# A change to a kernel

A Trainium2 kernel in Tile. Each change is traced through the code before it is run; then its result is given, and at the end why.

## The inputs

From the reference program:

~~~python
D_MODEL = 1024
BATCH = 1
SEQ = 1024
DEPTH = 1
N_Q_HEADS = 8
N_KV_HEADS = 2
HEAD_DIM = 64
WINDOW = 128
ATTN_BLOCK = WINDOW
ROPE_THETA = 10000.0
MLSTM_HEADS = 4
MLSTM_HEAD_DIM = 128
MLSTM_CHUNK = 64
CONV_WIDTH = 4
D_FF = -(-8 * D_MODEL // (3 * 256)) * 256
NORM_EPS = 1e-6
ATTN_Q_WIDTH = N_Q_HEADS * HEAD_DIM
ATTN_KV_WIDTH = N_KV_HEADS * HEAD_DIM
MLSTM_WIDTH = MLSTM_HEADS * MLSTM_HEAD_DIM
IN_SPLIT_SIZES = (ATTN_Q_WIDTH, ATTN_KV_WIDTH, ATTN_KV_WIDTH,
                  MLSTM_WIDTH, MLSTM_WIDTH, MLSTM_WIDTH, MLSTM_WIDTH,
                  MLSTM_HEADS, MLSTM_HEADS, D_MODEL, D_MODEL)
IN_WIDTH = sum(IN_SPLIT_SIZES)
RET_HEADS = 8
DSA_HEADS = 8
RET_WIDTH = RET_HEADS * HEAD_DIM
DSA_WIDTH = DSA_HEADS * HEAD_DIM
MIX_WIDTH = RET_WIDTH + DSA_WIDTH
IDX_HEADS = 8
IDX_DIM = 64
TOPK_MAX = 256
RET_CHUNK = 128
Q_BLOCK = 128
D_FF_2 = 2816
CONV_WIDTH_2 = 3
EPS = 1e-6
_drawn_inputs = setup_inputs
def setup_inputs(seed=0):
    out = dict(first_inputs(seed))
    for name, value in second_inputs(seed + 1).items():
        if name != "x":
            out[name + "_2"] = value
    return out
def setup_inputs(seed=0):
    import zlib
    import numpy as np
    out = dict(_drawn_inputs(seed))
    spreads = {}
    factors = {'conv_b': 8.0,
     'attn_sinks': 7.722,
     'mix_norm_post_2': 4.027,
     'ffn_norm_pre_2': 3.753,
     'ffn_norm_post_2': 5.511,
     'conv_b_2': 7.57}
    for name, (base, spread) in spreads.items():
        noise = np.random.default_rng([zlib.crc32(name.encode()), seed]).standard_normal(out[name].shape)
        drawn = base * np.exp(spread * noise) if base else spread * noise
        out[name] = __import__('jax').numpy.asarray(drawn.astype(out[name].dtype))
    for name, factor in factors.items():
        out[name] = (out[name] * factor).astype(out[name].dtype)
    return out
~~~

## The kernel

This version passes the check below. Parts that the changes do not touch are left out, as marked.

~~~python
import itertools
import math
from contextlib import ExitStack
import numpy as np
import concourse.bass as bass
from concourse import mybir
F32 = mybir.dt.float32
F32R = mybir.dt.float32r
BF16 = mybir.dt.bfloat16
I32 = mybir.dt.int32
AF = mybir.ActivationFunctionType
ALU = mybir.AluOpType
AX = mybir.AxisListType
P = 128
S = 1024
D = 1024
NT = S // P
KT = D // P
NF = 22
EPS = 1e-6
HALF = 512
# ... lines 22 to 26 left out
C_NORMW = C_CONVB + 8
C_GPREM = C_NORMW + 4
NCOLS = C_GPREM + 8
# ... lines 30 to 42 left out
def pipeline(n, stages):
    for step in range(n + len(stages) - 1):
        for k in reversed(range(len(stages))):
            if stages[k] and 0 <= step - k < n:
                stages[k](step - k)
class Steps:
    def __init__(self):
        self.now, self.due, self.quota = 0, {}, 0.0
    def at(self, lag, fn, early=False):
        self.due.setdefault((self.now + lag, early), []).append(fn)
    def run(self, early=False):
        for fn in self.due.pop((self.now, early), []):
            fn()
class Builder:
    def __init__(self, tc, I, out, dbg=None):
        self.tc, self.nc, self.I, self.out, self.dbg = tc, tc.nc, I, out, dbg or {}
    def pool(self, es, name, bufs=1, space=None):
        kw = dict(name=name, bufs=bufs, reuse_waits="tile")
        if space is not None:
            kw["space"] = space
        return es.enter_context(self.tc.tile_pool(**kw))
    def setup(self, es):
        nc = self.nc
        self.split_engine = nc.vector
        self.big = self.pool(es, "big", 3)
        self.wp = self.pool(es, "wp")
        self.cp = self.pool(es, "cp")
        self.rows = self.pool(es, "rows", 3)
        self.psp = es.enter_context(self.tc.tile_pool(name="psp", bufs=8, space=bass.MemoryType.PSUM))
        self.dram = es.enter_context(self.tc.tile_pool(name="dram", bufs=1, space=bass.MemoryType.DRAM))
        self.ident = self.cp.tile([P, P], F32, name="ident")
        nc.sync.dma_start(self.ident, self.I["ident"])
        self.cols = self.cp.tile([P, NCOLS], F32, name="cols")
        nc.sync.dma_start(self.cols, self.I["cols"])
        self.shift_f = self.cp.tile([P, KT], F32, name="shift_f")
        self.ones = self.cp.tile([P, P], F32, name="ones")
        nc.vector.memset(self.ones, 1.0)
        self.ccol = self.cp.tile([P, KT], F32, name="ccol")
# ... lines 81 to 86 stand in the diff
        return self.psp.tile([P, 512], F32, tag="pd", bufs=4, name="pd")
    def bigtile(self, shape, dt):
        return self.big.tile(shape, dt, tag="big", name="big")
    def weights(self, src, n=2048, dst=None):
        nc = self.nc
        raw = self.wp.tile([P, n], F32, tag="raw", bufs=1, name="raw")
        nc.sync.dma_start(raw, src)
        hi = dst([P, n]) if dst else self.wp.tile([P, n], F32R, tag="whi", bufs=2, name="whi")
        nc.scalar.activation(hi, raw, AF.Copy)
        lo = dst([P, n]) if dst else self.wp.tile([P, n], F32R, tag="wlo", bufs=2, name="wlo")
        self.split_engine.tensor_tensor(out=lo, in0=raw, in1=hi.bitcast(F32), op=ALU.subtract)
        return hi, lo
    def mm3(self, ps, lh, ll, rh, rl, start, stop):
        mm = self.nc.tensor.matmul
        mm(ps, lh, rh, start=start, stop=False)
        mm(ps, lh, rl, start=False, stop=False)
        mm(ps, ll, rh, start=False, stop=stop)
    def row(self, src):
        t = self.rows.tile([P, D], F32, tag="row", name="row")
        self.nc.sync.dma_start(t, src.partition_broadcast(P))
        return t
    def rstd(self, pool, ssum, n, width, eps=EPS):
        nc = self.nc
        v = pool.tile([P, width], F32, tag="rs_v", bufs=8, name="rs_v")
        nc.vector.tensor_scalar(v, ssum, 1.0 / n, eps, op0=ALU.mult, op1=ALU.add)
        r = pool.tile([P, width], F32, tag="rs_r", bufs=8, name="rs_r")
        nc.gpsimd.tensor_tensor(out=r, in0=v, in1=self.mhalf[:, :width], op=ALU.pow)
        return r
    def norm_rows(self, pool, x, xn, arow):
        nc = self.nc
        junk = pool.tile([P, D], BF16, tag="junk", bufs=1, name="junk")
        ss = pool.tile([P, 1], F32, tag="ss", bufs=8, name="ss")
        nc.scalar.activation(junk, x, AF.Square, accum_out=ss)
        r = self.rstd(pool, ss, D, 1)
        nc.vector.scalar_tensor_tensor(xn, x, r, arow, op0=ALU.mult, op1=ALU.mult)
    def transpose_split(self, x, c0, tbl, big, kt0, nkt, shift=None):
        nc = self.nc
        for g in range(0, nkt, 4):
# ... lines 125 to 128 left out
            src = ps[:, : n * P].rearrange("p (k t) -> p k t", k=n)
            hi = big[:, 0, kt0 + g : kt0 + g + n, tbl * P : (tbl + 1) * P]
# ... lines 131 to 139 left out
    def out_proj(self, pool, bigs, unit0, x_src, x_dst, grow, arow, shift, w0):
# ... lines 141 to 144 left out
        def part(u, w, tb):
# ... lines 146 to 148 left out
            junk = pool.tile([P, D], BF16, tag="junk", bufs=1, name="junk")
            nc.scalar.activation(junk[:, :256], ps[:, :256], AF.Square, accum_out=sss[:, tb, u : u + 1])
        def finish(tb):
            xin = pool.tile([P, D], F32, tag="xin", bufs=2, name="xin")
            nc.sync.dma_start(xin, x_src[tb * P : (tb + 1) * P, :])
            ss = pool.tile([P, 1], F32, tag="ss1", bufs=8, name="ss1")
# ... lines 155 to 159 left out
        def turn(tb):
            if tb % 4 == 0:
                nxt.append(self.bigtile([P, 2, KT, HALF], F32R))
            self.transpose_split(mix[:, tb, :], 0, tb % 4, nxt[-1], 0, KT, shift)
# ... lines 164 to 173 left out
    def ffn(self, pool, bigs, unit_gu, unit_dn, conv, x_src, x_dst, grow, arow):
        nc = self.nc
        acc = None
        nxt = []
        if True:
# ... lines 179 to 181 left out
            def gate_up(f):
                wh, wl = self.weights(self.I["wu"][unit_gu + f], dst=hid_tile if f == 0 else None)
# ... lines 184 to 186 left out
                for h in range(2):
# ... lines 188 to 195 left out
                    if conv:
                        cs = []
                        for j in range(2):
# ... lines 199 to 201 left out
                            raw = pool.tile([P, 2 + HALF], F32, tag=f"raw{j}", bufs=2, name="craw")
# ... lines 203 to 221 left out
            def down(gs):
                nonlocal acc
                ws = [self.weights(self.I["wu"][unit_dn + g]) for g in gs]
                if acc is None:
                    acc = self.bigtile([P, NT, D], F32)
                for tb in range(NT):
                    tok = slice(tb * P, (tb + 1) * P)
# ... lines 229 to 245 left out
            def finish(tb):
                a = acc[:, tb, :]
                if arow is None:
                    if tb == 0:
                        nxt.append(self.bigtile([P, NT, D], F32))
                    xin = nxt[0][:, tb, :]
                else:
                    xin = pool.tile([P, D], F32, tag="xin", bufs=2, name="xin")
                nc.sync.dma_start(xin, x_src[tb * P : (tb + 1) * P, :])
                ss = pool.tile([P, 1], F32, tag="ss1", bufs=8, name="ss1")
                junk = pool.tile([P, D], BF16, tag="junk", bufs=1, name="junk")
                nc.scalar.activation(junk, a, AF.Square, accum_out=ss)
                r = self.rstd(pool, ss, D, 1)
                (nc.vector if tb == NT - 1 else nc.gpsimd).tensor_tensor(out=a, in0=a, in1=grow, op=ALU.mult)
                nc.vector.scalar_tensor_tensor(xin, a, r, xin, op0=ALU.mult, op1=ALU.add)
                nc.sync.dma_start(x_dst[tb * P : (tb + 1) * P, :], xin)
                if arow is not None:
                    self.norm_rows(pool, xin, a, arow)
            def turn(tb):
                if tb % 4 == 0:
                    nxt.append(self.bigtile([P, 2, KT, HALF], F32R))
                self.transpose_split(acc[:, tb, :], 0, tb % 4, nxt[-1], 0, KT)
# ... lines 268 to 274 left out
                    gate_up(ready)
                    ready += 1
                if ready < NF and len(groups) == NF // 2 or ready < NF - 3:
                    gate_up(ready)
                    ready += 1
                down(gs)
            if arow is not None:
# ... lines 282 to 296 stand in the diff
        g = (R_GPOSTM, None, R_GPREF, R_GPOSTF)[j]
        c0 = D * (2 + j)
        acc = tile()
        nc.gpsimd.memset(acc, 0.0)
        nc.sync.dma_start(acc[0:1, :], self.I["b_ada"][:, c0 : c0 + D])
        raws = []
        for k in range(KT + 1):
            if k < KT:
                raws.append(tile())
                nc.sync.dma_start(raws[k], self.I["w_ada"][k * P : (k + 1) * P, c0 : c0 + D])
            if k:
                nc.vector.scalar_tensor_tensor(acc, raws[k - 1], self.ccol[:, k - 1 : k], acc, op0=ALU.mult, op1=ALU.add)
                yield
        if g is None:
            ps = self.pd()
            for k in range(KT):
                nc.tensor.matmul(ps[:, k : k + 1], acc[:, k * P : (k + 1) * P], self.ones[:, 0:1], start=True, stop=True)
            nc.scalar.activation(self.shift_f, ps[:, :KT], AF.Copy)
            return
        gv = tile()
        nc.sync.dma_start(gv[0:1, :], self.I["rowvecs"][g : g + 1, :])
        for c in range(2):
            cs = slice(c * 512, (c + 1) * 512)
            ps = self.pd()
            nc.tensor.matmul(ps, self.ones, acc[:, cs], start=True, stop=True)
# ... lines 322 to 372 stand in the diff
        for k in range(KT):
            w = slice(k * n, (k + 1) * n)
            self.mm3(ps[:, :n], big[:, 0, k, tok], big[:, 1, k, tok], wh[:, w], wl[:, w], k == 0, k == KT - 1)
        return ps
    def feat_major(self, bigs, h, wh, wl, j, n=256):
        ps = self.pd()
        for k in range(KT):
# ... lines 380 to 396 stand in the diff
            steps.at(lag, lambda i=i: piece(i), early=True)
        return w
    def t1k(self, name):
        return self.mx.tile([P, 256], F32, tag="t1k", bufs=self.rings[0], name=name)
    def t2k(self, name, dt=F32):
        return self.mx.tile([P, 512], dt, tag="t2k", bufs=self.rings[1], name=name)
    def rotate(self, src, heads, tb):
# ... lines 404 to 407 left out
        sv, av, bv = (x.rearrange("p (h d) -> p h d", d=64) for x in (src, a, b))
        nc.vector.tensor_tensor(out=av, in0=sv, in1=cos[:, None, :].to_broadcast([P, heads, 64]), op=ALU.mult)
        for o, i in ((0, 32), (32, 0)):
            nc.vector.tensor_tensor(
                out=bv[:, :, o : o + 32], in0=sv[:, :, i : i + 32],
                in1=sin[:, None, o : o + 32].to_broadcast([P, heads, 32]), op=ALU.mult)
        nc.gpsimd.tensor_tensor(out=a, in0=a, in1=b, op=ALU.add)
        return a
    def split_keys(self, k, st):
        nc = self.nc
        v = st.rearrange("p (h v e d) -> p h v e d", h=2, v=2, e=2)
        for h in range(2):
# ... lines 420 to 428 stand in the diff
            nc.scalar.activation(
                dst[:, :, tb * P : (tb + 1) * P], ps[:, h * 256 : (h + 1) * 256].rearrange("p (v t) -> p v t", t=P), AF.Copy)
    def split_heads(self, src):
        nc = self.nc
        st = self.t2k("qs", F32R)
        v = st.rearrange("p (h v d) -> p h v d", h=4, v=2)
        sv = src.rearrange("p (h d) -> p h d", d=64)
        nc.scalar.activation(v[:, :, 0, :], sv, AF.Copy)
        nc.gpsimd.tensor_tensor(out=v[:, :, 1, :], in0=sv, in1=v[:, :, 0, :].bitcast(F32), op=ALU.subtract)
        return st
    def stack_heads(self, st, dst):
        nc = self.nc
        ps = self.ps()
# ... lines 442 to 455 stand in the diff
            out=r, in0=pos[:, :, None].to_broadcast([P, NT, 32]), in1=inv[:, None, :].to_broadcast([P, NT, 32]), op=ALU.mult)
        for scale in (4096.0, 1.0):
            nc.vector.tensor_scalar(k, r, 1.0 / (2 * math.pi * scale), MAGIC, op0=ALU.mult, op1=ALU.add)
            nc.vector.tensor_scalar(k, k, MAGIC, None, op0=ALU.subtract)
            for piece in TWO_PI:
                nc.vector.scalar_tensor_tensor(r, k, -piece * scale, r, op0=ALU.mult, op1=ALU.add)
        cs = self.rows.tile([P, 2, NT, 64], F32, tag="row", name="cs1")
        cos, sin = cs[:, 0], cs[:, 1]
        lim = 3.1415925
        c = tmp.tile([P, NT, 32], F32, name="rc")
        nc.vector.tensor_scalar(c, r, math.pi / 2, None, op0=ALU.add)
        nc.vector.tensor_scalar(k, c, math.pi, -2 * math.pi, op0=ALU.is_gt, op1=ALU.mult)
        nc.vector.tensor_add(c, c, k)
        for t in (r, c):
            nc.vector.tensor_scalar(t, t, lim, -lim, op0=ALU.min, op1=ALU.max)
        nc.scalar.activation(sin[:, :, 32:64], r, AF.Sin)
        nc.scalar.activation(cos[:, :, 0:32], c, AF.Sin)
        nc.vector.tensor_copy(cos[:, :, 32:64], cos[:, :, 0:32])
        nc.vector.tensor_scalar(sin[:, :, 0:32], sin[:, :, 32:64], -1.0, None, op0=ALU.mult)
        self.cos, self.sin = cos, sin
    def swa_keys(self, steps, kt, va, gates):
        nc = self.nc
        def project(tb, ps):
            k = self.rotate(ps[:, :128], 2, tb)
            nc.scalar.activation(va[:, tb, :], ps[:, 128:256], AF.Copy)
# ... lines 481 to 487 stand in the diff
        sink, nsink = self.sinks[:, g * 4 : (g + 1) * 4], self.nsinks[:, g * 4 : (g + 1) * 4]
        def project(tb, ps):
            q = self.rotate(ps[:, :256], 4, tb)
            nk = 2 if tb else 1
            n = nk * P
            it = {}
            def split():
                it["q"] = self.split_heads(q)
            def turn():
                it["qt"] = self.t2k("qt", F32R)
                self.stack_heads(it["q"], it["qt"])
            def scores():
                keys = slice((tb + 1 - nk) * P, (tb + 1) * P)
# ... lines 501 to 503 left out
                for a in range(2):
                    s = self.t2k("sws")
                    it["s"].append(s)
                    ps = self.ps()
                    for j in range(2):
                        for v in range(2):
                            nc.tensor.matmul(ps[:, j * n : (j + 1) * n], it["qt"][:, (2 * a + j) * P : (2 * a + j + 1) * P],
                                             kt[:, g, v, keys], start=v == 0, stop=v == 1)
# ... lines 512 to 517 left out
                es = self.mx.tile([P, 4], F32, tag="sw_es", bufs=3, name="sw_es")
# ... lines 519 to 540 left out
            def scale():
                den = it["den"]
                nc.vector.reciprocal(den, den)
                y = it["yn"] = self.t1k("y")
                nc.vector.tensor_tensor(
                    out=y.rearrange("p (h d) -> p h d", d=64), in0=it["y"][:, :256].rearrange("p (h d) -> p h d", d=64),
                    in1=den[:, :, None].to_broadcast([P, 4, 64]), op=ALU.mult)
# ... lines 548 to 576 left out
        nc.scalar.activation(e, e, AF.Exp, scale=-1.0)
# ... lines 578 to 583 left out
        nc.scalar.activation(e, e, AF.Ln, bias=1.0)
# ... lines 585 to 627 left out
        ps = self.ps()
# ... lines 629 to 634 left out
        big = self.bigtile([P, 8 * S], F32)
# ... lines 636 to 655 left out
        st = {"qk": qk, "tho": tho}
# ... lines 657 to 664 left out
    def mlstm_pair(self, steps, pool, p, st):
# ... lines 666 to 738 left out
        def finish(h, c):
# ... lines 740 to 748 left out
            def turn():
                for j in range(2):
                    nc.tensor.transpose(pys[j][:, c * P : (c + 1) * P], y[:, j * P : (j + 1) * P], self.ident)
                if c == 3:
                    for j in range(2):
                        yt = self.t2k("lnt")
                        hd = 2 * p + j
                        nc.vector.tensor_scalar(yt, pys[j], self.cols[:, C_NORMW + hd : C_NORMW + hd + 1], 0.5, op0=ALU.mult, op1=ALU.mult)
                        nc.sync.dma_start(self.ym[:, hd, h * HALF : (h + 1) * HALF], yt)
# ... lines 758 to 769 left out
        self.nc.scalar.activation(tg, ps, AF.Tanh, scale=0.5)
        self.nc.sync.dma_start(dst[:, 2 * u + j, h * HALF : (h + 1) * HALF], tg)
    def merge_load(self, dst, src, k):
        nc = self.nc
        raw = self.rows.tile([P, S], F32, tag="row", name="yraw")
# ... lines 775 to 777 left out
    def merge_unit(self, steps, out, u):
        nc = self.nc
        ts = {}
        def fetch(j, h):
            f, tok = 2 * u + j, slice(h * HALF, (h + 1) * HALF)
            ts[j, h] = []
            for b in range(2):
                tg = self.mx.tile([P, HALF], F32, tag=f"mtg{b}", bufs=3 - b, name="mtg")
                nc.sync.dma_start(tg, (self.tga, self.tgm)[b][:, f, tok])
                ts[j, h].append(tg)
        def part(j, h, b, ps):
# ... lines 789 to 792 left out
            if b == 0:
                if (j, h) != (1, 1):
                    steps.at(1, lambda: fetch(j + (h == 1), 1 - h), early=True)
                return
            f = 2 * u + j
            def add():
                nc.gpsimd.tensor_tensor(out=sm, in0=sm, in1=tg, op=ALU.add)
            def split():
                hi = out[h][:, 0, f, :]
                nc.scalar.activation(hi, sm, AF.Copy, scale=0.5)
                nc.vector.scalar_tensor_tensor(out[h][:, 1, f, :], sm, 0.5, hi.bitcast(F32), op0=ALU.mult, op1=ALU.subtract)
# ... lines 804 to 810 stand in the diff
        self.ym = self.dram.tile([P, 4, S], F32, name="ym_d")
        self.tga = self.dram.tile([P, KT, S], F32, name="tga_d")
        self.tgm = self.dram.tile([P, KT, S], F32, name="tgm_d")
# ... lines 814 to 820 stand in the diff
        bg = []
        def tick(body, pace=1.0):
            steps.run(early=True)
            steps.quota += pace
            while steps.quota >= 1:
                steps.quota -= 1
                if bg and next(bg[0], bg) is bg:
                    bg.pop(0)
            body()
            steps.run()
            steps.now += 1
# ... lines 832 to 848 stand in the diff
                    part = self.merge_unit(steps, out, u)
                    for j in range(2):
                        for h in range(2):
                            for b in range(2):
                                def body():
                                    ps = self.pd()
                                    tok = slice(h * HALF, (h + 1) * HALF)
                                    for k in range(4):
                                        c = slice(b * 1024 + k * 256 + j * P, b * 1024 + k * 256 + (j + 1) * P)
# ... lines 858 to 868 stand in the diff
                    else:
                        if u == 3:
                            p = int(name[4])
                            st, conv, values, ogate = self.mlstm_units(lambda: self.mls, p)
                        fn = values if u == 2 else ogate
                    for tb in range(NT):
                        tick(lambda: fn(tb, self.tok_major(bigs, tb, *w, n)), pace)
                else:
                    if name[:4] == "pair":
                        fn, pace = (lambda j, h, ps: conv(u, j, h, ps)), 0.38
                    else:
                        if u == 0:
                            self.mlstm_pair(steps, self.mls, p, st)
                        if (name, u) == ("gm", 3):
                            assert not bg
                            es2.close()
                            self.mx, self.rings = self.pool(es2, "mg"), (0, 2)
                            ys = [self.bigtile([P, 2, 4, S], F32R), self.mx.tile([P, 2, 4, S], F32R, name="ysplit")]
                            for k in range(4):
                                steps.at(k, lambda k=k: self.merge_load(ys[0], self.ya, k))
                                steps.at(4 + k, lambda k=k: self.merge_load(ys[1], self.ym, k))
                            out = [self.bigtile([P, 2, KT, HALF], F32R) for _ in range(2)]
                        fn, pace = (lambda j, h, ps: self.branch_gate((self.tga, self.tgm)[p], u, j, h, ps)), 0.38
                    for j in range(2):
                        for h in range(2):
                            ps = self.pd()
                            for half in range(2):
                                def body():
                                    for k in range(4 * half, 4 * half + 4):
                                        c = slice(k * 256 + j * P, k * 256 + (j + 1) * P)
                                        self.mm3(ps, w[0][:, c], w[1][:, c], bigs[h][:, 0, k, :], bigs[h][:, 1, k, :], k == 0, k == KT - 1)
                                    if half:
                                        fn(j, h, ps)
                                tick(body, pace)
                if (name, u) == ("pair0", 3):
                    es2.close()
                    self.mx, self.rings = self.pool(es2, "mls"), (3, 10)
                    self.mls = self.mx
                    bg += [self.ada_rest(j) for j in range(4)]
                w = w2
            while bg:
                if next(bg[0], bg) is bg:
                    bg.pop(0)
            while steps.due:
# ... lines 913 to 938 stand in the diff
        nc.sync.dma_start(cs, I["cossin2"])
        self.cos, self.sin = cs[:, 0], cs[:, 1]
        self.causal = pool.tile([P, P], F32, name="causal")
        nc.sync.dma_start(self.causal, I["causal"])
        self.upper = pool.tile([P, P], F32, name="upper")
        nc.sync.dma_start(self.upper, I["upper"])
        self.rtab = pool.tile([P, 16], F32, name="rtab")
        nc.sync.dma_start(self.rtab, I["rtab"])
    @staticmethod
    def chunks(n):
        return [(0, n)] if n <= 512 else [(0, n // 2), (n // 2, n // 2)]
    def index_unit(self, steps, kit):
        nc = self.nc
        def project(tb, ps):
            nc.scalar.activation(self.wabs[:, tb, :], ps[:, 128:136], AF.Abs, scale=(8 * 64) ** -0.5)
            nc.scalar.activation(self.wsgn[:, tb, :], ps[:, 128:136], AF.Sign)
            nc.scalar.activation(self.av[:, tb, :], ps[:, 136:200], AF.Copy)
# ... lines 956 to 962 stand in the diff
        def project(tb, ps):
            q = self.rotate(ps[:, :256], 4, tb)
            qt = next(qring)
            n = (tb + 1) * P
            box = []
            def scores(h):
                hd = 4 * u + h
                rl = self.rows.tile([P, S], F32, tag="row", name="rl")
                for c0, cn in self.chunks(n):
                    ps = self.pd()
                    for v in range(2):
                        nc.tensor.matmul(ps[:, :cn], qt[:, h * P : (h + 1) * P], kit[:, v, c0 : c0 + cn], start=v == 0, stop=v == 1)
                    nc.scalar.activation(rl[:, c0 : c0 + cn], ps[:, :cn], AF.Relu, scale=self.wabs[:, tb, hd : hd + 1])
# ... lines 976 to 983 left out
            steps.at(1, lambda: box.append(self.split_heads(q)), early=True)
            steps.at(2, lambda: self.stack_heads(box[0], qt), early=True)
# ... lines 986 to 988 left out
    def top_k(self, isc):
# ... lines 990 to 999 left out
        for i, tb in enumerate(tbs):
# ... lines 1001 to 1003 left out
        def count(f, i, op, out):
            w = (tbs[i] + 1) * P
            junk = self.mx.tile([P, S], BF16, tag="tk_junk", bufs=1, name="tk_junk")
            nc.vector.tensor_scalar(junk[:, :w], isc[tbs[i]], f[:, i : i + 1], 0.0, op0=op, op1=ALU.add, accum_out=out[:, i : i + 1])
        def signs(f, i):
            w = (tbs[i] + 1) * P
            junk = self.mx.tile([P, S], BF16, tag="tk_junka", bufs=1, name="tk_junka")
# ... lines 1011 to 1038 left out
        lo, hi, up = (tile(k, I32) for k in ("lo", "hi", "up"))
        lo, hi, ua = lo[:, a0:], hi[:, a0:], up[:, a0:]
        nc.vector.tensor_scalar(lo, ta, 0xFFFF, None, op0=ALU.bitwise_and)
        nc.vector.tensor_scalar(lo, lo, 1.0, None, op0=ALU.add)
        nc.vector.tensor_scalar(hi, ta, 16, 0xFFFF, op0=ALU.logical_shift_right, op1=ALU.bitwise_and)
# ... lines 1044 to 1046 left out
        nc.vector.scalar_tensor_tensor(ua, hi, 16, lo, op0=ALU.logical_shift_left, op1=ALU.bitwise_or)
# ... lines 1048 to 1060 left out
        for i, tb in reversed(list(enumerate(tbs))):
# ... lines 1062 to 1080 left out
        big = self.bigtile([P, 8 * S], F32)
# ... lines 1082 to 1088 left out
        def turn(v, dst, tb):
            ps = self.ps()
            for j in range(2):
                nc.tensor.transpose(ps[:, j * P : (j + 1) * P], v[:, j * P : (j + 1) * P], self.ident)
            nc.scalar.activation(dst[:, :, tb * P : (tb + 1) * P], ps[:, :256].rearrange("p (j t) -> p j t", j=2), AF.Copy)
# ... lines 1094 to 1180 left out
        for i, tb in enumerate((NT - 1 - k, k)):
# ... lines 1182 to 1187 left out
        pos, dens = {}, {}
        def start():
            for tb in tbs:
                pos[tb] = self.psp.tile([P, 512], F32, tag="py", bufs=1, name="py") if tb == tbs[0] else self.pd()
# ... lines 1192 to 1214 left out
        def turn(s, pts):
            for c, c0 in enumerate(range(0, NT + 1, 4)):
                m = min(4, NT + 1 - c0)
                ps = self.ps()
                for b in range(m):
                    nc.tensor.transpose(ps[:, b * P : (b + 1) * P], s[:, (c0 + b) * P : (c0 + b + 1) * P], self.ident)
                pt = self.t2k("dpt")
                if c == 1:
                    nc.vector.tensor_copy(pt[:, : m * P], ps[:, : m * P])
                else:
                    nc.scalar.activation(pt[:, : m * P], ps[:, : m * P], AF.Copy)
                pts.append(pt)
# ... lines 1227 to 1244 left out
    def block2_mixer(self, bigs):
        nc = self.nc
        ET = mybir.EngineType
        self.ret = self.dram.tile([P, 4, S], F32, name="ret_d")
        self.aq = self.dram.tile([S, 512], F32, name="aq_d")
        wu = lambda name, g=0: self.I["wu"][UNITS[name] + g]
        with ExitStack() as es:
# ... lines 1252 to 1263 left out
            self.kat = pool.tile([P, 2, S], F32R, name="kat")
# ... lines 1265 to 1271 left out
            kit = xb[:, 0 : 2 * S].rearrange("p (v s) -> p v s", v=2)
# ... lines 1273 to 1279 left out
            for i, (name, g) in enumerate(units):
                tbs = range(2 if name == "iq" else 0, NT)
                m = len(tbs)
                if name == "kx":
                    fn = self.index_unit(steps, kit)
                elif name == "iq":
                    fn = self.index_scores(steps, g, kit, qring, isc)
                elif name == "aq":
                    fn = self.sparse_queries(g)
                else:
                    if name == "rq":
                        ret = self.retention_units(steps, g)
                    fn = ret[name]
                nxt = units[i + 1] if i + 1 < len(units) else ("wout2", 0)
                w2 = self.weights_later(steps, wu(*nxt), range(m - 4, m))
# ... lines 1295 to 1316 left out
            def ret_part(i, eng):
                h, kt = divmod(i, 4)
                raw = self.rows.tile([P, HALF], F32, tag="row", name="rraw")
                nc.sync.dma_start(raw, self.ret[:, kt, h * HALF : (h + 1) * HALF])
                hi = out[h][:, 0, kt, :]
                nc.scalar.activation(hi, raw, AF.Copy)
                eng.tensor_tensor(out=out[h][:, 1, kt, :], in0=raw, in1=hi.bitcast(F32), op=ALU.subtract)
            for k in range(NT // 2):
                head = self.sparse_pair(steps, k, qts, sring, isc, out)
                for h in range(8):
                    if h == 1 and k < NT // 2 - 1:
                        nxt = load(k + 1, 0)
                    if (k, h) == (0, 2):
                        w2 = self.weights_later(steps, wu("wout2", 1), range(4, 8))
                    steps.run(early=True)
                    head(h)
                    steps.run()
                    if k and h in (3, 5):
                        ret_part(2 * k - 2 + h // 5, nc.gpsimd)
                    steps.now += 1
# ... lines 1337 to 1339 left out
            while steps.due:
                steps.run(early=True)
                steps.run()
                steps.now += 1
        return out, (w, w2)
    def run(self):
        I = self.I
        vec = lambda i: self.row(I["rowvecs"][i : i + 1, :])
        mod = lambda i: self.row(self.modrow[i : i + 1, :])
        with ExitStack() as es:
            self.setup(es)
# ... lines 1351 to 1358 stand in the diff
                bigs = self.ffn(pool, bigs, UNITS["gu"], UNITS["dn"], False, x1, x2, mod(3), vec(R_MPRE2))
            bigs, w0 = self.block2_mixer(bigs)
            with ExitStack() as es2:
                pool = self.pool(es2, "of2")
                bigs = self.out_proj(pool, bigs, UNITS["wout2"], x2, x3, vec(R_MPOST2), vec(R_FPRE2), None, w0)
                self.ffn(pool, bigs, UNITS["gu2"], UNITS["dn2"], True, x3, self.out, vec(R_FPOST2), None)
INV_FREQ = (np.float64(10000.0) ** (-np.arange(32) / 32.0)).astype(np.float32)
def _unit(w, cols):
    w = w[:, cols]
    return np.ascontiguousarray(w.reshape(-1, P, w.shape[1]).transpose(1, 0, 2)).reshape(P, -1)
def _pairs(w, n, width=256):
    return [_unit(w, slice(i * width, (i + 1) * width)) for i in range(n)]
def _gate_up(g, u):
    return [_unit(np.concatenate([g[:, i * P : (i + 1) * P], u[:, i * P : (i + 1) * P]], 1), slice(None)) for i in range(NF)]
def _down(w):
    return [_unit(w[i * 256 : (i + 1) * 256], slice(None)) for i in range(NF // 2)]
def _unit_table():
    t, n = {}, 0
    for name, count in (("qa", 2), ("pair0", 4), ("pair1", 4), ("ga", 4), ("gm", 4), ("br", 4), ("wout", 4), ("gu", NF),
# ... lines 1378 to 1382 left out
UNITS = _unit_table()
def host_arrays(inp):
# ... lines 1385 to 1401 left out
    w2 = a["w_in_2"][0]
# ... lines 1403 to 1430 left out
    sel = np.zeros((36, 4, P), f)
    for h in range(4):
        sel[h, h] = sel[32 + h, h] = 1
# ... lines 1434 to 1443 left out
    pos = np.arange(P)[:, None]
# ... lines 1445 to 1465 left out
~~~

## The check

Each version is built for the chip and then run in the instruction-level simulator with its race detector on. The run must end, and the outputs must be finite and agree with the reference within bounds. A version can fail by a data race, a semaphore race, a deadlock, NaN or inf, wrong values, a read of memory that it has not written, or a refusal by the build. The simulator fills memory that was never written with NaN and refuses most reads of bytes that still belong to an earlier tile. Tile gives a tile its slot at its first write; tiles of one tag take their slots in the order in which the code first writes them, while other ready work may be reordered; a deadlock over slots is found when the kernel is built.

## Change 1, to the kernel above

~~~diff
--- before.py
+++ after.py
@@ -81,6 +81,8 @@
         nc.sync.dma_start(self.ccol, self.I["c"])
         self.mhalf = self.cp.tile([P, 8], F32, name="mhalf")
         nc.vector.memset(self.mhalf, -0.5)
+        self.zeros = self.cp.tile([P, 8], F32, name="zeros")
+        nc.vector.memset(self.zeros, 0.0)
     def ps(self):
         return self.psp.tile([P, 512], F32, tag="pa", bufs=3, name="pa")
     def pd(self):
@@ -282,15 +284,6 @@
                 turn(NT - 2)
                 turn(NT - 1)
         return nxt
-    def ada_part(self, acc, stage, c0):
-        nc = self.nc
-        n = acc.shape[1]
-        nc.gpsimd.memset(acc, 0.0)
-        nc.sync.dma_start(acc[0:1, :], self.I["b_ada"][:, c0 : c0 + n])
-        for k in range(KT):
-            raw = stage(k)
-            nc.sync.dma_start(raw, self.I["w_ada"][k * P : (k + 1) * P, c0 : c0 + n])
-            nc.vector.scalar_tensor_tensor(acc, raw, self.ccol[:, k : k + 1], acc, op0=ALU.mult, op1=ALU.add)
     def ada_rest(self, j):
         nc = self.nc
         tile = lambda: self.rows.tile([P, D], F32, tag="row", name="row")
@@ -322,51 +315,65 @@
             nc.vector.scalar_tensor_tensor(acc[0:1, cs], ps[0:1, :], 1.0 if j == 2 else 0.0, gv[0:1, cs], op0=ALU.add, op1=ALU.mult)
             yield
         nc.sync.dma_start(self.modrow[j : j + 1, :], acc[0:1, :])
-    def first_norm(self):
-        nc = self.nc
-        bigs = []
+    def first_norm(self, pool, gp):
+        nc, I = self.nc, self.I
         xt = self.bigtile([P, KT, S], F32)
         stg = [self.bigtile([P, 4, 2048], F32) for _ in range(2)]
-        with ExitStack() as es:
-            pool = self.pool(es, "n1")
-            acc = pool.tile([P, 2048], F32, name="ada_acc")
-            ss = pool.tile([P, NT], F32, name="n1_ss")
-            xs = []
-            for tb in range(NT):
-                xin = pool.tile([P, D], F32, tag="xin", bufs=4, name="xin")
-                nc.sync.dma_start(xin, self.I["x"][tb * P : (tb + 1) * P, :])
-                xs.append(xin)
-            self.ada_part(acc, lambda k: stg[k // 4][:, k % 4, :], 0)
-            def stat(tb):
-                junk = pool.tile([P, D], BF16, tag="junk", bufs=1, name="junk")
-                nc.scalar.activation(junk, xs[tb], AF.Square, accum_out=ss[:, tb : tb + 1])
-                r = self.rstd(pool, ss[:, tb : tb + 1], D, 1)
-                nc.scalar.activation(xs[tb], xs[tb], AF.Copy, scale=r)
-            def turn(tb):
-                for g in range(2):
-                    ps = self.ps()
-                    for k in range(4):
-                        kt = g * 4 + k
-                        nc.tensor.transpose(ps[:, k * P : (k + 1) * P], xs[tb][:, kt * P : (kt + 1) * P], self.ident)
-                    nc.scalar.activation(xt[:, g * 4 : g * 4 + 4, tb * P : (tb + 1) * P], ps.rearrange("p (k t) -> p k t", k=4), AF.Copy)
-            pipeline(NT, [stat, turn])
-            ps = self.pd()
-            for j in range(2 * KT):
-                nc.tensor.matmul(ps[:, j : j + 1], acc[:, j * P : (j + 1) * P], self.ones[:, 0:1], start=True, stop=True)
-            ab = pool.tile([P, 2, KT], F32, name="n1_ab")
-            nc.scalar.activation(ab[:, 1, :], ps[:, 0:KT], AF.Copy)
-            nc.vector.scalar_tensor_tensor(ab[:, 0, :], ps[:, KT : 2 * KT], 1.0, self.cols[:, C_GPREM : C_GPREM + KT], op0=ALU.add, op1=ALU.mult)
-            for h in range(2):
-                big = self.bigtile([P, 2, KT, HALF], F32R)
-                bigs.append(big)
-                for k in range(KT):
-                    src = xt[:, k, h * HALF : (h + 1) * HALF]
-                    nc.vector.tensor_scalar(src, src, ab[:, 0, k : k + 1], ab[:, 1, k : k + 1], op0=ALU.mult, op1=ALU.add)
-                    hi = big[:, 0, k, :]
-                    nc.scalar.activation(hi, src, AF.Copy)
-                    eng = nc.gpsimd if k % 3 == 2 else nc.vector
-                    eng.tensor_tensor(out=big[:, 1, k, :], in0=src, in1=hi.bitcast(F32), op=ALU.subtract)
-        return bigs
+        acc = pool.tile([P, 2048], F32, name="ada_acc")
+        ss = pool.tile([P, NT], F32, name="n1_ss")
+        eps = pool.tile([P, 1], F32, name="n1_eps")
+        nc.gpsimd.memset(eps, EPS)
+        nc.gpsimd.memset(acc, 0.0)
+        xs = []
+        ada = lambda k: nc.sync.dma_start(stg[k // 4][:, k % 4, :], I["w_ada"][k * P : (k + 1) * P, 0:2048])
+        for tb in range(NT):
+            xin = pool.tile([P, D], F32, tag="xin", bufs=6, name="xin")
+            nc.sync.dma_start(xin, I["x"][tb * P : (tb + 1) * P, :])
+            xs.append(xin)
+            if tb == 5:
+                self.load_rope(gp)
+                nc.sync.dma_start(acc[0:1, :], I["b_ada"][:, 0:2048])
+            if tb >= 5:
+                ada(tb - 5)
+        for k in range(3, KT):
+            ada(k)
+        def stat(tb):
+            junk = pool.tile([P, D], BF16, tag="junk", bufs=1, name="junk")
+            m = ss[:, tb : tb + 1]
+            nc.scalar.activation(junk, xs[tb], AF.Square, scale=D ** -0.5, accum_out=m)
+            nc.gpsimd.tensor_tensor(out=m, in0=m, in1=eps, op=ALU.add)
+            nc.gpsimd.tensor_tensor(out=m, in0=m, in1=self.mhalf[:, 0:1], op=ALU.pow)
+        def scale(tb):
+            nc.scalar.activation(xs[tb], xs[tb], AF.Copy, scale=ss[:, tb : tb + 1])
+        def turn(tb):
+            for g in range(2):
+                ps = self.ps()
+                for k in range(4):
+                    kt = g * 4 + k
+                    nc.tensor.transpose(ps[:, k * P : (k + 1) * P], xs[tb][:, kt * P : (kt + 1) * P], self.ident)
+                nc.scalar.activation(xt[:, g * 4 : g * 4 + 4, tb * P : (tb + 1) * P], ps.rearrange("p (k t) -> p k t", k=4), AF.Copy)
+        pipeline(NT, [stat, scale, turn])
+        self.rope_tables(pool)
+        for k in range(KT):
+            nc.vector.scalar_tensor_tensor(acc, stg[k // 4][:, k % 4, :], self.ccol[:, k : k + 1], acc, op0=ALU.mult, op1=ALU.add)
+        ps = self.pd()
+        for j in range(2 * KT):
+            nc.tensor.matmul(ps[:, j : j + 1], acc[:, j * P : (j + 1) * P], self.ones[:, 0:1], start=True, stop=True)
+        ab = gp.tile([P, 2, KT], F32, name="n1_ab")
+        nc.vector.tensor_copy(ab[:, 1, :], ps[:, 0:KT])
+        nc.vector.scalar_tensor_tensor(ab[:, 0, :], ps[:, KT : 2 * KT], 1.0, self.cols[:, C_GPREM : C_GPREM + KT], op0=ALU.add, op1=ALU.mult)
+        return xt, ab
+    def modulate(self, xt, ab, big, h, k):
+        nc = self.nc
+        src = xt[:, k, h * HALF : (h + 1) * HALF]
+        a, b = ab[:, 0, k : k + 1], ab[:, 1, k : k + 1]
+        if k % 2:
+            nc.vector.tensor_scalar(src, src, a, b, op0=ALU.mult, op1=ALU.add)
+        else:
+            nc.scalar.activation(src, src, AF.Identity, scale=a, bias=b)
+        hi = big[:, 0, k, :]
+        nc.scalar.activation(hi, src, AF.Copy)
+        nc.vector.tensor_tensor(out=big[:, 1, k, :], in0=src, in1=hi.bitcast(F32), op=ALU.subtract)
     def tok_major(self, bigs, tb, wh, wl, n):
         big, tok = bigs[tb // 4], slice(tb % 4 * P, (tb % 4 + 1) * P)
         ps = self.pd()
@@ -380,17 +387,17 @@
             w = slice(k * n + j * P, k * n + (j + 1) * P)
             self.mm3(ps, wh[:, w], wl[:, w], bigs[h][:, 0, k, :], bigs[h][:, 1, k, :], k == 0, k == KT - 1)
         return ps
-    def weights_later(self, steps, src, lags):
-        nc = self.nc
-        raw = self.wp.tile([P, 2048], F32, tag="raw", bufs=1, name="raw")
+    def weights_later(self, steps, src, lags, n=2048):
+        nc = self.nc
+        raw = self.wp.tile([P, n], F32, tag="raw", bufs=1, name="raw")
         nc.sync.dma_start(raw, src)
         w = []
-        n = 2048 // len(lags)
+        m = n // len(lags)
         def piece(i):
             if i == 0:
-                w.append(self.wp.tile([P, 2048], F32R, tag="whi", bufs=2, name="whi"))
-                w.append(self.wp.tile([P, 2048], F32R, tag="wlo", bufs=2, name="wlo"))
-            c = slice(i * n, (i + 1) * n)
+                w.append(self.wp.tile([P, n], F32R, tag="whi", bufs=2, name="whi"))
+                w.append(self.wp.tile([P, n], F32R, tag="wlo", bufs=2, name="wlo"))
+            c = slice(i * m, (i + 1) * m)
             nc.scalar.activation(w[0][:, c], raw[:, c], AF.Copy)
             nc.gpsimd.tensor_tensor(out=w[1][:, c], in0=raw[:, c], in1=w[0][:, c].bitcast(F32), op=ALU.subtract)
         for i, lag in enumerate(lags):
@@ -420,9 +427,8 @@
             sb = k[:, None, h * 64 : (h + 1) * 64].to_broadcast([P, 2, 64])
             nc.scalar.activation(v[:, h, 0], sb, AF.Copy)
             nc.gpsimd.tensor_tensor(out=v[:, h, 1], in0=sb, in1=v[:, h, 0].bitcast(F32), op=ALU.subtract)
-    def stack_keys(self, st, dsts, tb):
-        nc = self.nc
-        ps = self.ps()
+    def stack_keys(self, st, dsts, tb, ps):
+        nc = self.nc
         for i in range(4):
             nc.tensor.transpose(ps[:, i * P : (i + 1) * P], st[:, i * P : (i + 1) * P].bitcast(F32), self.ident)
         for h, dst in enumerate(dsts):
@@ -442,14 +448,16 @@
         for h in range(4):
             nc.tensor.transpose(ps[:, h * P : (h + 1) * P], st[:, h * P : (h + 1) * P].bitcast(F32), self.ident)
         nc.scalar.activation(dst, ps, AF.Copy)
+    def load_rope(self, pool):
+        self.posi = pool.tile([P, NT], I32, name="posi")
+        self.nc.sync.dma_start(self.posi, self.I["pos"])
+        self.inv = pool.tile([P, 32], F32, name="inv")
+        self.nc.sync.dma_start(self.inv, self.I["inv_freq"].partition_broadcast(P))
     def rope_tables(self, tmp):
         nc = self.nc
-        posi = tmp.tile([P, NT], I32, name="posi")
-        nc.sync.dma_start(posi, self.I["pos"])
         pos = tmp.tile([P, NT], F32, name="posf")
-        nc.vector.tensor_copy(pos, posi)
-        inv = tmp.tile([P, 32], F32, name="inv")
-        nc.sync.dma_start(inv, self.I["inv_freq"].partition_broadcast(P))
+        nc.vector.tensor_copy(pos, self.posi)
+        inv = self.inv
         r = tmp.tile([P, NT, 32], F32, name="rang")
         k = tmp.tile([P, NT, 32], F32, name="rk")
         nc.vector.tensor_tensor(
@@ -481,7 +489,7 @@
             nc.vector.tensor_tensor(out=gates[:, tb, :], in0=ps[:, 256:264], in1=self.bif, op=ALU.add)
             st = self.t2k("ks", F32R)
             steps.at(1, lambda: self.split_keys(k, st), early=True)
-            steps.at(2, lambda: self.stack_keys(st, [kt[:, h] for h in range(2)], tb), early=True)
+            steps.at(2, lambda: self.stack_keys(st, [kt[:, h] for h in range(2)], tb, self.pd()), early=True)
         return project
     def swa_unit(self, steps, g, kt, va):
         nc = self.nc
@@ -804,7 +812,7 @@
             add()
             steps.at(1, split)
         return part
-    def block1_mixer(self, bigs):
+    def block1_mixer(self):
         nc = self.nc
         ET = mybir.EngineType
         self.ya = self.dram.tile([P, 4, S], F32, name="ya_d")
@@ -814,7 +822,7 @@
         self.modrow = self.dram.tile([4, D], F32, name="modrow")
         wu = lambda name, i=0: self.I["wu"][UNITS[name] + i]
         steps = Steps()
-        seq = [("k0", 0), ("qa", 0), ("qa", 1)]
+        seq = [("qa", 0), ("qa", 1)]
         for p, gate in enumerate(("ga", "gm")):
             seq += [(f"pair{p}", w) for w in (3, 0, 1, 2)] + [(gate, u) for u in range(4)]
         seq += [("br", u) for u in range(4)]
@@ -832,17 +840,44 @@
         with ExitStack() as es:
             gp = self.pool(es, "gp")
             gates = gp.tile([P, NT, 8], F32, name="gates")
+            es.enter_context(self.tc.manual_schedule(engines={ET.PE, ET.DVE, ET.Activation, ET.Pool}))
             with ExitStack() as es2:
-                tmp = self.pool(es2, "swt")
-                self.load_block1_consts(gp, tmp)
-                self.rope_tables(tmp)
+                tmp = self.pool(es2, "n1")
+                xt, ab = self.first_norm(tmp, gp)
+                w = self.weights_later(steps, self.I["wu0"], range(4), KT * 264)
             es2 = ExitStack()
             self.mx, self.rings = self.pool(es2, "mx1"), (6, 10)
             swa = self.pool(es2, "swa")
             kt = swa.tile([P, 2, 2, S], F32R, name="swa_k")
             va = swa.tile([P, NT, P], F32, name="swa_v")
-            w = self.weights(self.I["wu0"], KT * 264)
-            es.enter_context(self.tc.manual_schedule(engines={ET.PE, ET.DVE, ET.Activation, ET.Pool}))
+            self.load_block1_consts(gp)
+            bigs = [self.bigtile([P, 2, KT, HALF], F32R) for _ in range(2)]
+            steps.run(early=True)
+            for i in range(4):
+                self.modulate(xt, ab, bigs[0], 0, i)
+            fn = self.swa_keys(steps, kt, va, gates)
+            for i in range(2 * KT):
+                h, k = divmod(i, KT)
+                if i % 2 == 0 and i < 6:
+                    steps.now += 1
+                    steps.run(early=True)
+                if i == 6:
+                    steps.now += 1
+                    w2 = self.weights_later(steps, wu("qa", 0), (3, 3, 3, 4))
+                if i + 4 < 2 * KT:
+                    self.modulate(xt, ab, bigs[(i + 4) // KT], *divmod(i + 4, KT))
+                if k == 0:
+                    pss = [self.pd() if h == 0 else self.psp.tile([P, 512], F32, tag="py", bufs=1, name="py") if q == 3 else self.ps() for q in range(4)]
+                for q in range(4):
+                    c, tok = slice(k * 264, (k + 1) * 264), slice(q * P, (q + 1) * P)
+                    self.mm3(pss[q][:, :264], bigs[h][:, 0, k, tok], bigs[h][:, 1, k, tok], w[0][:, c], w[1][:, c], k == 0, k == KT - 1)
+                if k == KT - 1:
+                    for q in range(4):
+                        fn(4 * h + q, pss[q])
+                if i in (10, 13, 15):
+                    steps.now += 1
+                    steps.run(early=True)
+            w = w2
             for i, (name, u) in enumerate(seq):
                 w2 = self.weights_later(steps, wu(*(seq[i + 1] if i + 1 < len(seq) else ("wout", 0))), range(4, 8))
                 if name == "br":
@@ -858,11 +893,9 @@
                                         self.mm3(ps, w[0][:, c], w[1][:, c], ys[b][:, 0, k, tok], ys[b][:, 1, k, tok], k == 0, k == 3)
                                     part(j, h, b, ps)
                                 tick(body, 0)
-                elif name in ("k0", "qa") or name[:4] == "pair" and u >= 2:
+                elif name == "qa" or name[:4] == "pair" and u >= 2:
                     n, pace = 256, 0.6
-                    if name == "k0":
-                        n, fn, pace = 264, self.swa_keys(steps, kt, va, gates), 0
-                    elif name == "qa":
+                    if name == "qa":
                         fn, pace = self.swa_unit(steps, u, kt, va), 1.4
                         if u == 0:
                             bg.append(self.mlstm_gates(gates, gp))
@@ -913,26 +946,26 @@
                 tick(lambda: None, 0)
             es2.close()
         return out, (w,)
-    def load_block1_consts(self, pool, tmp):
+    def load_block1_consts(self, pool):
         nc, I = self.nc, self.I
         self.bif = pool.tile([P, 8], F32, name="bif")
         nc.sync.dma_start(self.bif, I["b_if"].partition_broadcast(P))
         self.sinks = pool.tile([P, 8], F32, name="sinks")
         nc.sync.dma_start(self.sinks, I["sinks"].partition_broadcast(P))
-        self.nsinks = pool.tile([P, 8], F32, name="nsinks")
-        nc.vector.tensor_scalar(self.nsinks, self.sinks, -1.0, None, op0=ALU.mult)
         self.band = pool.tile([P, 256], F32, name="band")
         nc.sync.dma_start(self.band, I["band"])
-        sel = tmp.tile([36, 512], F32, name="sel")
-        nc.sync.dma_start(sel, I["sel"])
+        self.nsinks = pool.tile([P, 8], F32, name="nsinks")
+        nc.gpsimd.tensor_sub(self.nsinks, self.zeros, self.sinks)
+        self.identb = pool.tile([P, P], BF16, name="identb")
+        nc.gpsimd.tensor_copy(self.identb, self.ident)
         self.selr = pool.tile([36, 512], F32R, name="selr")
-        nc.vector.tensor_copy(self.selr, sel)
-        self.identb = pool.tile([P, P], BF16, name="identb")
-        nc.vector.tensor_copy(self.identb, self.ident)
-        lm = tmp.tile([P, P], F32, name="lmask_f")
-        nc.sync.dma_start(lm, I["lmask"])
         self.lmask = pool.tile([P, 512], BF16, name="lmask")
-        nc.vector.tensor_copy(self.lmask.rearrange("p (c l) -> p c l", c=4), lm[:, None, :].to_broadcast([P, 4, P]))
+        sel = self.t2k("sel")
+        nc.sync.dma_start(sel[0:36, :], I["sel"])
+        nc.gpsimd.tensor_copy(self.selr, sel[0:36, :])
+        lm = self.t2k("lmask_f")
+        nc.sync.dma_start(lm[:, :P], I["lmask"])
+        nc.gpsimd.tensor_copy(self.lmask.rearrange("p (c l) -> p c l", c=4), lm[:, None, :P].to_broadcast([P, 4, P]))
     def load_block2_consts(self, pool):
         nc, I = self.nc, self.I
         cs = self.rows.tile([P, 2, NT, 64], F32, tag="row", name="cs2")
@@ -956,7 +989,7 @@
             k = self.rotate(ps[:, :128], 2, tb)
             st = self.t2k("ks", F32R)
             steps.at(1, lambda: self.split_keys(k, st))
-            steps.at(2, lambda: self.stack_keys(st, (kit, self.kat), tb))
+            steps.at(2, lambda: self.stack_keys(st, (kit, self.kat), tb, self.ps()))
         return project
     def index_scores(self, steps, u, kit, qring, isc):
         nc = self.nc
@@ -1351,8 +1384,7 @@
             x1 = self.dram.tile([S, D], F32, name="x1_d")
             x2 = self.dram.tile([S, D], F32, name="x2_d")
             x3 = self.dram.tile([S, D], F32, name="x3_d")
-            bigs = self.first_norm()
-            bigs, w0 = self.block1_mixer(bigs)
+            bigs, w0 = self.block1_mixer()
             with ExitStack() as es2:
                 pool = self.pool(es2, "of1")
                 bigs = self.out_proj(pool, bigs, UNITS["wout"], I["x"], x1, mod(0), mod(2), self.shift_f, w0)
~~~

### Trace

1. Hunks in order.
   - `zeros` [P,8] is added to `cp`.
   - `ada_part` goes.
   - `first_norm` takes `pool, gp`, uses three `big` tiles, an `xin` ring of 6, `pa`, one `pd` and `rope_tables`, and returns `xt, ab`; `modulate` is new.
   - `weights_later` takes `n` and cuts it into pieces of `m = n // len(lags)` columns in tags `raw`, `whi`, `wlo`.
   - `stack_keys` takes its PSUM tile from the caller.
   - `load_rope` is split off; `swa_keys` passes `self.pd()`.
   - `block1_mixer` drops `k0` from `seq` and unrolls it as 16 trips that advance `steps.now` by hand.
   - The constants move to `t2k` staging and Pool copies; the index unit passes `self.ps()`; `run` calls `block1_mixer()`.

2. `zeros` is read by `nc.gpsimd.tensor_sub(self.nsinks, self.zeros, self.sinks)`. The memset in `setup` writes it first and the shapes are both [P,8]. All operands are SBUF, so Pool may use them. The sum 0 - sinks equals the old product with -1.

3. Norm arithmetic. `Square` with `scale=D ** -0.5` gives x²/D, so `m` is the mean; Pool adds `eps`, then raises to -0.5. These Pool steps are consecutive instructions, but each core keeps its own partitions and Tile adds the waits. `scale(tb)` runs one pipeline step later and reads `ss`. The final trip, tb = 7, is scaled at step 8 and turned at step 9. The value matches the old `rstd`.

4. The `xin` ring has 6 slots for 8 tiles. Tile 6's DMA needs `turn(0)` to end. `turn(0)` needs only `xs[0]` and `ident`, both independent of tiles 6 and 7, and SP is not among the manually scheduled engines. The `w_ada` rows 0, 1 and 2 are loaded at tb 5, 6, 7 and rows 3 to 7 afterwards, so all eight are written once before the accumulate loop. `acc` is memset before its row 0 DMA. No gap there.

5. Big slots: `xt` plus two `stg` fill three. `bigs[0]` and `bigs[1]` follow once the accumulate on VectorE has read `stg`. That loop precedes the modulate calls in program order, so the slots come free. `modulate` for h = 0, k = 0..3 runs before trip 0; trip i adds item i + 4. Trip 0 uses k = 0, trip 4 uses k = 4 (added at trip 0), trip 8 uses h = 1, k = 0 (added at trip 4), trip 15 uses item 15 (added at trip 11). Each is written before it is multiplied. `AF.Identity` with pointer scale and bias computes scale·x + bias, as the Trainium skill's ScalarE page gives for ACTIVATE.

6. PSUM: trip 0 takes four `pd` tiles, trip 8 three `pa` and one `py`, eight banks in all. Each accumulation has its own tile and starts with `k == 0`, so no two open groups share a zero region; the Trainium skill's PSUM page makes that the condition for `first_mm`. At trip 13 `stack_keys` takes `pd` tiles, whose first four were read by `fn` at trip 7. No bank is stuck.

7. Rotate's ring: does calling `fn` four times at trip 7 exhaust `t1k` (6)? Lines 404 to 407, where `a` and `b` are made, are left out. If both are `t1k`, the four `a` tiles live until the splits at trip 10, while each `b` ends at its Pool add. With slots taken from free ones at first write, at most four live `a` plus one `b` are needed, which fits. A strictly rotating ring would be different, so a small risk of deadlock is left open.

8. Timing of the first weights. `weights_later(steps, self.I["wu0"], range(4), KT * 264)` is called at now = 0, with m = 2112/4 = 528, two k each. The first `steps.run(early=True)` runs piece 0 (k 0, 1). Trip 0 sets now = 1 and runs piece 1 (k 2, 3), trip 2 piece 2 (k 4, 5), trip 4 piece 3 (k 6, 7). Trip 2 needs k 2, trip 4 needs k 4, trip 6 needs k 6. All are on time.

9. Timing of the second weights. Trip 6 sets now = 4 and calls `self.weights_later(steps, wu("qa", 0), (3, 3, 3, 4))`. The keys are (7, early) for pieces 0, 1, 2 and (8, early) for piece 3, with m = 512. Piece 3 writes columns 1536 to 2047. Trip 7 calls `fn` at now = 4: splits due at 5, stacks at 6. Trip 10 sets now = 5 and runs the splits; trip 13 sets 6 and runs the stacks; trip 15 calls `fn` for tb 4..7, then sets now = 7 and runs pieces 0, 1, 2 and four splits scheduled by... 

10. Correction to complete step 9: the last four splits were scheduled at now = 6, with lag 1, so they do fall due at 7; their stacks fall due at 8. Nothing advances the counter after that. `w = w2` follows, then the seq loop begins with now = 7.

11. Is piece 3 run before `qa` first uses it? Seq item 0 calls `weights_later` for `qa` 1 (due 11..14), sets `fn`, then the first `tick`. `tick` does `steps.run(early=True)` at now = 7, whose list was already popped at trip 15, so it runs nothing. Then `body()` evaluates `self.tok_major(bigs, 0, *w, n)` with n = 256. Its k = 6 slice is columns 1536 to 1791 and k = 7 is 1792 to 2047, in both `whi` and `wlo`. Only after the body does `steps.now += 1` give 8, and the second tick runs piece 3. The matmuls for tb = 0 therefore read a quarter of each tile before any write in program order; PE and Activation are in `manual_schedule`, and Tile sees piece 3 as a later write over a read, which it orders after.

12. What is in those bytes? `whi` and `wlo` have two slots each; `wu0` took one and its last matmuls run through trip 15, so `qa` 0, first written in trip 15, takes the other. The printed code shows no earlier tile of these tags, so the unused slot has never been written and holds NaN; the other slot would hold stale `wu0` data. Either way the access is illegal.

13. The `raw` DMA for `qa` 1 is coded before piece 3 reads the old `raw`, with one slot. Its write waits for that reader; piece 3 depends on nothing from the new tile, so this is delay, not a cycle.

14. Constants: `sel` and `lm` staging tiles are written by DMA before the Pool copies, in SBUF, and `[0:36, :]` matches `selr`. The space total cannot be formed since `gp`'s contents are partly left out.

15. Weighing: the early use in step 11 holds on every schedule, because program order itself places the read before the write. The open point of step 7 is only possible. The forecast is a read of unwritten `whi`/`wlo` columns 1536 to 2047 by the first `qa` token block; NaN downstream would be its consequence.

Verdict before the run: it reads memory that it has not written, or goes out of bounds (chance of passing: 4 in 100).

### Result

The version read memory that it had not written, or went out of bounds.

~~~text
RuntimeError: Attempt to read data for sbuf tensor whi_740 (id: 85) accessed memory that's uninitialized
~~~

## Trying a fix

Step 11 found this fault: `whi_740` is the `whi` tile of `qa` 0. With lags `(3, 3, 3, 4)` from now = 4, piece 3 waits for 8, while the first `tick` multiplies at 7. The last lag must be 3, so that trip 15 writes columns 1536 to 2047.

~~~diff
--- before.py
+++ after.py
@@ -864,5 +864,5 @@
                 if i == 6:
                     steps.now += 1
-                    w2 = self.weights_later(steps, wu("qa", 0), (3, 3, 3, 4))
+                    w2 = self.weights_later(steps, wu("qa", 0), (3, 3, 3, 3))
                 if i + 4 < 2 * KT:
                     self.modulate(xt, ab, bigs[(i + 4) // KT], *divmod(i + 4, KT))
~~~

All four pieces now fall due at 7 and run in trip 15, so `whi` and `wlo` are whole before `tok_major` reads them. The piece width stays 512, and the old `raw` has its last read before the DMA for `qa` 1 is coded. No tile or byte is added. The key stacks of blocks 4 to 7 still run at 8, before those keys are likely needed. The remaining risk is a later fault that this early stop hid, such as a ring in the left-out lines. Chance of passing: 88 in 100.

The patched version passed the check.

The pass confirms that the early read is gone; the patched version was not run on a chip. The patch cures the fault: piece 3 is now coded before the matmuls that need it. It gives up only the placing of that piece's split behind the first `qa` body, and the rest of the change stays. The `range(4, 8)` calls of the `seq` loop need no such mending; the loop that runs the ticks behind `range(m - 4, m)` is left out, so only the pass speaks for it. The pass tests the hunks together and proves none alone.

## Why change 1 failed

The rule comes from the code and the simulator: the counter must reach a deferred write's due step before the first body that reads it, because `tick` advances `steps.now` only after `body()`. A read coded before its write finds bytes that were never written, as here, or bytes that an earlier tile left in the slot. Before the change, `range(4, 8)` finished within a unit's eight ticks. On a chip the result would be at risk too: the code makes two of eight contraction slices for token block 0 use bytes not yet written (not run).

The trace in hindsight. Step 11 decided it, on the due times of step 9.

Step 10's "Nothing advances the counter after that" holds only until the first `tick` ends, which does `steps.now += 1`.

Step 4's "needs only `xs[0]` and `ident`" is false: `turn(0)` also writes a `pa` tile and `xt`, and needs `scale(0)`, which reads `ss`.

Step 7 rested on left-out lines 404 to 407. The first message is a simulator read, so the build had ended: the slot deadlock doubt of step 7 is settled for that version, and step 13's "not a cycle" is borne out. The patched version keeps the `t1k` use of step 7 and passed as well.

To carry over. When a loop driven by a shared step counter is unrolled by hand, compute each deferred write's due step and compare it with the counter value at the first read, noting whether the counter advances before or after the body, and whether the list of that step is run before the read.
